# A change to a kernel

A Trainium2 kernel in raw Bass. Each change is traced through the code before it is run; then its result is given, and at the end why.

## The inputs

From the reference program:

~~~python
D_MODEL = 2048
BATCH = 1
SEQ = 256
DEPTH = 1
HEAD_DIM = 128
N_HEADS = D_MODEL // HEAD_DIM
MIX_W = N_HEADS * HEAD_DIM
A_HEADS = 3 * N_HEADS // 8
C_HEADS = N_HEADS // 4
B_HEADS = N_HEADS - A_HEADS - C_HEADS
A_W = A_HEADS * HEAD_DIM
B_W = B_HEADS * HEAD_DIM
C_W = C_HEADS * HEAD_DIM
DIL_PATTERNS = ((128, 1), (512, 4), (2048, 16))
BAND_BLK = 128
NSA_KV = 2
NSA_GROUP = B_HEADS // NSA_KV
KV_W = NSA_KV * HEAD_DIM
CMP_LEN = 32
CMP_STRIDE = 16
SLC_LEN = 64
SLC_TOPN = 8
NSA_WINDOW = 512
FORCE = 1e4
MOBA_BLK = 256
MOBA_TOPK = 3
GATHER_QBLK = 16
REL_BUCKETS = 32
REL_MAX_DIST = 1024
PEER_HEADS = 8
PEER_NKEYS = 128
PEER_EXPERTS = PEER_NKEYS * PEER_NKEYS
PEER_DQ = 256
PEER_TOPK = 16
PEER_TOKBLK = 128
PLE_DIM = 256
EPS = 1e-6
PROJ_SPLITS = (A_W, A_W, A_W, B_W, KV_W, KV_W, KV_W, KV_W, KV_W, KV_W, 3 * B_HEADS, C_W, C_W, C_W)
PROJ_COLS = sum(PROJ_SPLITS)
PROJ_BOUNDS = tuple(int(c) for c in np.cumsum(PROJ_SPLITS)[:-1])
_drawn_inputs = setup_inputs
def setup_inputs(seed: int = 0) -> dict:
    key = jax.random.key(seed)
    k = jax.random.split(key, 20)
    f32 = jnp.float32
    def nrm(kk, shape, scale):
        return jax.random.normal(kk, shape, f32) * scale
    return {
        'x': nrm(k[0], (BATCH, SEQ, D_MODEL), 1.0),
        'p': nrm(k[1], (DEPTH, BATCH, SEQ, PLE_DIM), 1.0),
        'ln_mix': 1.0 + nrm(k[2], (DEPTH, D_MODEL), 0.02),
        'w_in': nrm(k[3], (DEPTH, D_MODEL, PROJ_COLS), D_MODEL ** -0.5),
        'cmp_wk': nrm(k[4], (DEPTH, CMP_LEN, HEAD_DIM, HEAD_DIM), (CMP_LEN * HEAD_DIM) ** -0.5),
        'cmp_wv': nrm(k[5], (DEPTH, CMP_LEN, HEAD_DIM, HEAD_DIM), (CMP_LEN * HEAD_DIM) ** -0.5),
        'cmp_pos': nrm(k[6], (DEPTH, CMP_LEN, HEAD_DIM), 0.1),
        'out_norm': 1.0 + nrm(k[7], (DEPTH, MIX_W), 0.02),
        'w_out': nrm(k[8], (DEPTH, MIX_W, D_MODEL), MIX_W ** -0.5),
        'rel_bias': nrm(k[9], (REL_BUCKETS, N_HEADS), 0.5),
        'ln_ffn': 1.0 + nrm(k[10], (DEPTH, D_MODEL), 0.02),
        'peer_wq': nrm(k[11], (DEPTH, D_MODEL, PEER_HEADS * PEER_DQ), D_MODEL ** -0.5),
        'peer_keys': nrm(k[12], (DEPTH, PEER_HEADS, 2, PEER_NKEYS, PEER_DQ // 2), (PEER_DQ // 2) ** -0.5),
        'peer_u': nrm(k[13], (DEPTH, PEER_EXPERTS, D_MODEL), D_MODEL ** -0.5),
        'peer_v': nrm(k[14], (DEPTH, PEER_EXPERTS, D_MODEL), PEER_HEADS ** -0.5),
        'ln_ple': 1.0 + nrm(k[15], (DEPTH, D_MODEL), 0.02),
        'ple_gate': nrm(k[16], (DEPTH, D_MODEL, D_MODEL), D_MODEL ** -0.5),
        'ple_proj': nrm(k[17], (DEPTH, PLE_DIM, D_MODEL), PLE_DIM ** -0.5),
        'ln_final': 1.0 + nrm(k[18], (D_MODEL,), 0.02),
    }
def setup_inputs(seed=0):
    import zlib
    import numpy as np
    out = dict(_drawn_inputs(seed))
    spreads = {}
    factors = {'out_norm': 2.83, 'ln_ffn': 8.617, 'ln_ple': 64.0, 'ln_final': 8.126}
    for name, (base, spread) in spreads.items():
        noise = np.random.default_rng([zlib.crc32(name.encode()), seed]).standard_normal(out[name].shape)
        drawn = base * np.exp(spread * noise) if base else spread * noise
        out[name] = __import__('jax').numpy.asarray(drawn.astype(out[name].dtype))
    for name, factor in factors.items():
        out[name] = (out[name] * factor).astype(out[name].dtype)
    return out
~~~

## The kernel

This version passes the check below. Parts that the changes do not touch are left out, as marked.

~~~python
import math
import numpy as np
import concourse.bass as bass
from concourse import mybir
SEQ, D, HD = 256, 2048, 128
P = 128
TT = SEQ // P
KT = D // P
A_H, B_H, C_H, KV = 6, 6, 4, 2
NH = A_H + B_H + C_H
GROUP = B_H // KV
GATES = 3 * B_H
# ... lines 13 to 15 left out
PEER_H, NKEYS, TOPK = 8, 128, 16
# ... lines 17 to 44 left out
VGATH = 672
VDENSE = D - VGATH
VCOLS = [460, 458, 458]
VRING = 4
VROWS = 8
VBODY = 8
# ... lines 51 to 82 left out
        self.eng, self.sem, self.n, self.base = eng, sem, 0, 0
# ... lines 84 to 92 left out
        self.before, self.per_turn = self.n, per_turn
# ... lines 94 to 97 left out
def build(nc, x, p, ln_mix, w_in, cmp_wk, cmp_wv, cmp_pos, out_norm, w_out, rel_bias, ln_ffn, peer_wq,
          peer_keys, peer_u, ln_ple, ple_gate, ple_proj, ln_final, table, xt, gmix_in, v_gathered, v_dense, out):
# ... lines 100 to 102 left out
    size = {fp32: 4, f32r: 4, i32: 4, u32: 4}
    def at(name, offset, shape, dt=fp32):
        return nc.alloc_sbuf_tensor_at(name, shape, dt, offset=base + offset)
    def placer(start):
        cursor = [start]
        def place(name, shape, dt=fp32):
            o = cursor[0]
            cursor[0] += -(-int(np.prod(shape[1:])) * size[dt] // 32) * 32
            return at(name, o, shape, dt)
        return place, cursor
    KB = 1024
    hres = at("hres", 0, [P, TT, D])
    xn = at("xn", 16 * KB, [P, TT, D])
    xraw = at("xraw", 0, [P, KT, SEQ])
    xnt = at("xnt", 16 * KB, [P, KT, SEQ])
    xsq = at("xsq", 136 * KB, [P, KT, SEQ])
    rstdb = at("rstdb", 184 * KB, [P, SEQ])
    xpart = at("xpart", 186 * KB, [P, XP, XK // 2, SEQ])
    gain = at("gain", 32 * KB, [P, D])
    bias = at("bias", 16 * KB, [P, NH, RLEN])
    raw = [at(f"raw{r}", (40 + 8 * r) * KB, [P, CHUNK_K, CHUNK_C]) for r in range(RING)]
    whi = [at(f"whi{b}", (72 + 8 * b) * KB, [P, CHUNK_K, CHUNK_C], f32r) for b in range(2)]
    wlo = [at(f"wlo{b}", (88 + 8 * b) * KB, [P, CHUNK_K, CHUNK_C], f32r) for b in range(2)]
    xthi = at("xthi", 104 * KB, [P, KT, SEQ], f32r)
    xtlo = at("xtlo", 120 * KB, [P, KT, SEQ], f32r)
    pr = at("pr", 136 * KB, [P, UNITS, SEQ])
    o_att = 0
    sc = [at(f"sc{b}", o_att + b * 1536, [P, RLEN]) for b in range(2)]
    pb = [at(f"pb{b}", o_att + 3072 + b * 1536, [P, RLEN]) for b in range(3)]
    gatest = at("gatest", o_att + 3072, [GATES, SEQ])
    pts = [at(f"pts{b}", o_att + 7680 + b * 1536, [P, RLEN]) for b in range(2)]
    diag = [at(f"diag{b}", o_att + 10752 + b * 1024, [P, TT, P]) for b in range(2)]
    wcmp = [at("wk_cmp", 136 * KB, [P, CMP_LEN, HD]), at("wv_cmp", 172 * KB, [P, CMP_LEN, HD])]
    orms = at("orms", 184 * KB, [P, 3, SEQ])
    wqraw = [at(f"wqraw{r}", (40 + 4 * r) * KB, [P, WQ_K, CHUNK_C]) for r in range(6)] + \
        [at(f"wqraw{r}", (152 + 4 * (r - 6)) * KB, [P, WQ_K, CHUNK_C]) for r in range(6, WQ_RING)]
    xf = at("xf", 136 * KB, [P, KT, SEQ])
    fsq = [at(f"fsq{b}", (168 + 2 * b) * KB, [P, TT, CHUNK_C]) for b in range(4)]
    qt = at("qt", 64 * KB, [P, 4, 2, SEQ])
    keyst = at("keyst", 190 * KB, [P, 2 * PEER_H, NKEYS])
    scores = at("scores", 168 * KB, [P, TT * PEER_H, 2, NKEYS])
    keys = at("keys", 176 * KB, [P, 2 * PEER_H, HD])
    pproj = [at(f"pproj{k}", (160, 32)[k] * KB, [P, D]) for k in range(PLE // P)]
    pp_keep = at("pp_keep", 16 * KB, [P, TT, D])
    pp_made = at("pp_made", 56 * KB, [P, TT, D])
    ptile = at("ptile", 40 * KB, [P, TT, PLE])
    ptt = at("ptt", 42 * KB, [P, PLE // P, SEQ])
    spread = at("spread", 32 * KB, [P, TT, NKEYS, P])
    rows = [at(f"rows{r}", (96 + 8 * r) * KB, [P, D]) for r in range(GRING)]
    early_rows = rows[:5] + [at(f"early_rows{r}", (72 + 8 * (r - 5)) * KB, [P, D]) for r in range(5, GRING)]
    HOTS = [2, 4]
    o_spread = [190 * KB, 160 * KB]
    tsl = [at("tsl0", 198 * KB, [P, 3, P]), at("tsl1", 201 * KB, [P, 3, P])]
    hot1 = [[at(f"hot1_{t}_{b}", o_spread[t] + 2 * b * KB, [P, TOKB, NKEYS]) for b in range(HOTS[t])]
# ... lines 157 to 163 stand in the diff
    vrow += [at(f"vrow{r}", 160 * KB + 8 * VDENSE + 4 * VGATH * (r - 5), [P, VGATH]) for r in (5, 6)]
    chi = [at(f"chi{b}", 16 * KB + 20 * VGATH + b * KB, [P, TT, P], f32r) for b in range(2)]
    clo = [at(f"clo{b}", 176 * KB + 4 * VRING * VDENSE + b * KB, [P, TT, P], f32r) for b in range(2)]
    assert 8 * VDENSE + 8 * VGATH <= 16 * KB and 4 * VRING * VDENSE + 2 * KB <= 24 * KB and 20 * VGATH + 2 * KB <= 16 * KB
    pp = at("pp", 136 * KB, [P, TT, D])
    squares = at("squares", 160 * KB, [P, TT, D])
    sig = [at(f"sig{b}", (152 + 2 * b) * KB, [P, TT * CHUNK_C]) for b in range(2)]
    place, cursor = placer(172 * KB)
    wg = place("wg", [P, KT, GATES])
    wghi = place("wghi", [P, KT, GATES], f32r)
    wglo = place("wglo", [P, KT, GATES], f32r)
    tabl = place("tabl", [BUCKETS + 2, NH + RLEN])
    rvec = at("rvec", 152 * KB, [NH, RLEN])
    assert cursor[0] <= 184 * KB
    place, cursor = placer(188 * KB)
    vct = place("vct", [P, KV, NCMP])
    xcmp = place("xcmp", [P, 2, CMP_LEN, KV, NCMP])
    kct = place("kct", [P, KV, NCMP])
    gates = place("gates", [P, TT, GATES])
    ksb = place("ksb", [KV * NCMP, 2, HD])
    vcm = place("vcm", [P, KV, HD])
    assert cursor[0] <= 200 * KB, cursor[0]
    place, cursor = placer(184 * KB)
    s1 = place("s1", [P, 2, NKEYS])
    s2 = place("s2", [P, 2, NKEYS])
    cand = place("cand", [P, TOPK, TOPK])
    cand2 = place("cand2", [P, TOPK, TOPK])
    pick = place("pick", [P, 2, TOPK, TOPK])
    assert cursor[0] <= 190 * KB
    place, cursor = placer(200 * KB)
    ident = place("ident", [P, P])
    ones = place("ones", [P, P])
    posn = at("posn", 200 * KB + 1024, [CMP_LEN, HD])
    ongn = at("ongn", 200 * KB + 1536, [NH, HD])
    gainn = at("gainn", 200 * KB + 2048, [2 * KT, HD])
    vrow.append(at("vrow_last", cursor[0], [P, VGATH]))
    slot_idx = place("slot_idx", [P, 2, TT * SLOTS])
    top = place("top", [P, 2, TOPK])
    topi = place("topi", [P, 2, TOPK], u32)
    topf = place("topf", [P, 2, TOPK])
    best = place("best", [P, TOPK])
    bestj = place("bestj", [P, TOPK], u32)
    bidx = place("bidx", [P, 2, TOPK], u32)
    bidxf = place("bidxf", [P, 2, TOPK])
    slot_row = place("slot_row", [P, TT * SLOTS], i32)
    slot_coef = place("slot_coef", [P, TT * SLOTS])
    post = place("post", [P, CMP_LEN])
    ongt = place("ongt", [P, NH])
    valid = place("valid", [P, 1])
    ssq = place("ssq", [P, TT])
    rstd = place("rstd", [P, TT])
    negmax = [place(f"negmax{b}", [P, TT]) for b in range(2)]
    zsum = [place(f"zsum{b}", [P, TT]) for b in range(2)]
    rz = [place(f"rz{b}", [P, TT]) for b in range(2)]
    picked = place("picked", [P, 2, TOPK])
    nbest = place("nbest", [P, 1])
    iota = place("iota", [P, NKEYS])
# ... lines 221 to 228 left out
    vidx = [place(f"vidx{r}", [P, TT, VBODY // 2], i32) for r in range(2)]
# ... lines 230 to 232 left out
    bank = [banks[:, b, :] for b in range(8)]
    X_BANKS = [(4, 8), (0, 4)]
    iotap = bank[2][:, 0:NKEYS]
    v_blocks = [slice(sum(VCOLS[:b]), sum(VCOLS[:b + 1])) for b in range(VBLK)]
    xps = [banks[:, a:b, :].rearrange("p b c -> p (b c)") for a, b in X_BANKS]
    rsmall = nc.dram_tensor("bias_of_heads", (1, NH * RLEN), fp32, kind="Internal").ap()
    rdram = nc.dram_tensor("bias_by_distance", (P, NH * RLEN), fp32, kind="Internal").ap()
    ppdram = nc.dram_tensor("p_projected", (P, TT, D), fp32, kind="Internal").ap()
    def sem(name):
        return nc.alloc_semaphore(name)
    dve_step, pool_step = sem("dve_step"), sem("pool_step")
    const_ready = sem("const_ready")
    xt_in = [sem(f"x_transposed_in{p}") for p in range(XP)]
    xt_ss, half_lo = sem("xt_square_sums"), sem("first_half_low")
    xt_part = sem("xt_square_parts")
    x_in, small_in, keys_in = sem("x_in"), sem("small_in"), sem("keys_in")
    wg_in, wcmp_in, pproj_in = sem("wg_in"), sem("wcmp_in"), sem("pproj_in")
    gain_in = sem("gain_in")
    norms = ["mix", "ffn", "ple", "fin"]
    norm_sq = {n: sem(f"{n}_squared") for n in norms[:3]}
    norm_root = {n: sem(f"{n}_root") for n in norms[:3]}
    norm_done = {n: sem(f"{n}_normed") for n in norms}
    tr_done = {n: sem(f"{n}_transposed") for n in norms[1:3]}
    tr_hi = {n: sem(f"{n}_xthi") for n in norms[:3]}
    tr_lo = {n: sem(f"{n}_xtlo") for n in ("mix", "ple")}
    stages = ["in", "out", "wq", "gate"]
    landed = [sem(f"weights_landed{r}") for r in range(RING)]
    hi_ready = {s: sem(f"{s}_whi") for s in stages if s != "wq"}
    lo_ready = {s: sem(f"{s}_wlo") for s in stages if s != "wq"}
    wq_landed = landed + [sem(f"query_weights_landed{r}") for r in range(RING, WQ_RING)]
    mm_done = {s: sem(f"{s}_products") for s in stages}
    evac = {s: sem(f"{s}_evacuated") for s in stages}
    NG = {"in": UNITS * P // CHUNK_C, "out": D // CHUNK_C, "wq": D // CHUNK_C, "gate": D // CHUNK_C}
    TURNS_BEFORE = {s: sum(NG[t] // 2 for t in stages[:n]) for n, s in enumerate(stages)}
    small_tr, small_sb = sem("small_transposed"), sem("small_copied")
    r_mm, r_sb, r_out, bias_in = sem("r_mm"), sem("r_sb"), sem("r_out"), sem("bias_in")
    r_small = sem("r_small")
    gate_hi, gate_lo, gate_mm, gate_sig = sem("gate_hi"), sem("gate_lo"), sem("gate_mm"), sem("gate_sig")
    gate_tr, gate_sb, cmp_tr = sem("gates_transposed"), sem("gates_copied"), sem("cmp_values_transposed")
    xcmp_ready, cmp_mm, cmp_sb = sem("xcmp_ready"), sem("cmp_mm"), sem("cmp_sb")
    s_score, s_biased, s_prob, s_diag = sem("scores_ready"), sem("biased"), sem("probs"), sem("diag_ready")
    s_pt, s_pts, s_pv, s_ot = sem("probs_transposed"), sem("probs_t_copied"), sem("pv_done"), sem("head_out")
    sq_added = sem("squares_added")
    g_sq, g_sum, g_root, g_rstd = sem("group_squares"), sem("group_sums"), sem("group_root"), sem("group_rstd")
    y_ready, y_hi, y_lo = sem("y_ready"), sem("y_hi"), sem("y_lo")
    kt_mm, kt_sb, sc_mm, sc_sb = sem("keys_transposed"), sem("keys_copied"), sem("key_scores"), sem("key_scores_copied")
    routed, gate_exp = sem("expert_rows"), sem("gate_exp")
    s1_ready, s1_read, chosen, unpacked = sem("step_scores"), sem("step_scores_read"), sem("experts_chosen"), sem("choices_unpacked")
    pick_step, nbest_ready, x_copied = sem("pick_step"), sem("nbest_ready"), sem("x_in_psum")
    fetched = [sem(f"rows_fetched{r}") for r in range(GRING)]
    eaten = sem("rows_used")
    gelu_ready = sem("gelu_ready")
    tsl_mm, tsl_sb = [[sem(f"{n}{t}") for t in range(TT)] for n in ("slots_transposed", "slots_copied")]
    hot_dist, hot_unit = sem("hot_distances"), sem("hot_units")
# ... lines 287 to 293 stand in the diff
    U_FETCHES = PEER_H * TT * TOPK // GRING
    coef_ready, pp_out, pp_in, p_in = sem("coef_ready"), sem("pp_out"), sem("pp_in"), sem("p_in")
    pt2_mm, pt2_sb, pp_mm, pp_sb = sem("p_transposed"), sem("p_copied"), sem("pp_mm"), sem("pp_sb")
    ple_added, out_sem = sem("ple_added"), sem("out_written")
    fin_root, v_final, sums_added = sem("final_root"), sem("v_last_products"), sem("v_sums_added")
    ple_sq, gained, fin_done = sem("ple_squares"), sem("gain_applied"), [sem(f"final_half{h}") for h in range(2)]
    T_BLOCKS = (0, 1, 2, 3)
    FIRST_OVER_HOTS = (5, 6, 7)
    T_BANKS = [(6, 7), (2, 5)]
    CALLS = calls()
    NC_ = len(CALLS)
    CMP_PARTS = 4
    CALL_AT = {2 * AT_GROUP[VW // 2] + 2 + c: c for c in range(3 * B_H + A_H)}
    CALL_AT |= {2 * AT_GROUP[KCC // 2 + 1] + 1 + n: 3 * B_H + A_H + n for n in range(C_H)}
    IN_CHUNKS = 2 * NG["in"]
    GATE_AT, GATE_TR_AT, CMP_AT, CMP_TR_AT = 3, 5, (12, 13, 15, 17), (18, 19)
    CMP_LOAD_AT = (8, 10, 12, 14)
    LAST_B, LAST_A = 2 * AT_GROUP[VW // 2] + 1 + 3 * B_H, 2 * AT_GROUP[VW // 2] + 1 + 3 * B_H + A_H
    SQUARE_B_AT, SUM_AT = LAST_B + 3, (LAST_B + 4, LAST_A + 3)
    ROOT_AT, RECIP_AT, SCALE_AT = (LAST_B + 5, LAST_A + 4), (LAST_B + 6, LAST_A + 5), (LAST_B + 7, LAST_A + 6)
    HEAD_ORD = {}
    for c, call in enumerate(CALLS):
        if call[7]:
            HEAD_ORD[call[4]] = len(HEAD_ORD)
    LAST = {c: call[4] for c, call in enumerate(CALLS) if call[8]}
    GROUPS = [(0, A_H), (A_H + B_H, NH), (A_H, A_H + B_H)]
    Y_ORDER = (2, 0, 1)
    def heads(n, units):
        a, b = GROUPS[n]
        return pr[:, units[a]:units[a] + b - a, :]
    PEER_STEPS = TT * PEER_H
    PAIRS = PEER_STEPS // 2
    HALF = PAIRS // TT
    SPREADS = P // TOKB
    PER_STEP = SPREADS // PEER_H
    PICK_AT = 13
    V_TURNS = NKEYS // VBODY
    WIDE_TURNS = 3
    WIDE_BANKS = {"out": [(0, 1), (4, 5)], "gate": [(0, 1), (3, 4)]}
    def wide(chunk_tile):
        return chunk_tile[:, :, :].rearrange("p (a b) c -> p a (b c)", b=2)
    def group_sum(stage, g):
        n, h = divmod(g, 2)
        if n < WIDE_TURNS:
            a = WIDE_BANKS[stage][n % 2][0]
            return banks[:, a:a + TT, h * CHUNK_C:(h + 1) * CHUNK_C]
        return bank[WIDE_BANKS[stage][n % 2][h]][:, :].rearrange("p (t c) -> p t c", t=TT)
    def products_for(g):
        return RING * (g // 2 + 1) if g // 2 < WIDE_TURNS else 2 * g + 2
    def weights_of(stage):
        return {"in": w_in, "out": w_out, "wq": peer_wq, "gate": ple_gate}[stage]
    block = nc.Block()
    with block:
        @block.sync
        def _(sp):
# ... lines 349 to 351 left out
            def stream(stage, ngroups, after=None, between=None):
# ... lines 353 to 355 left out
                def turn(i, peeled, narrow=False):
                    for r in range(RING):
# ... lines 358 to 364 left out
                        if narrow:
                            sp.dma_start(raw[r][:, :, :], view[:, r % 2, :, bass.ds(col, CHUNK_C)])\
                                .then_inc(landed[r], 16)
                        else:
                            sp.dma_start(wide(raw[r]), wide_view[:, r, :, bass.ds(2 * i * CHUNK_C, 2 * CHUNK_C)])\
                                .then_inc(landed[r], 16)
                turn(0, True)
                if between:
                    between()
                if stage == "gate":
                    sp.wait_ge(clo_ready, NKEYS)
                    sp.wait_ge(pp_out, 16)
                    sp.dma_start(pp[:, :, :], ppdram).then_inc(pp_in, 16)
                for i in range(1, ngroups // 2):
                    turn(i, False, narrow=i >= WIDE_TURNS)
            for n in range(IN_CHUNKS):
                g, half, r = IN_ORDER[n // 2], n % 2, n % RING
                if n >= RING:
                    sp.wait_ge(lo_ready["in"], n - RING + 1)
                col = g * CHUNK_C + (GATES if g >= QC // 2 else 0)
                rows_ = slice(half * CHUNK_K * P, (half + 1) * CHUNK_K * P)
                sp.dma_start(raw[r][:, :, :], w_in[0, rows_, col:col + CHUNK_C].rearrange("(k q) c -> q k c", q=P))\
                    .then_inc(landed[r], 16)
                if n == 1:
                    sp.dma_start(wg[:, :, :], w_in[0, :, GATE_COL:GATE_COL + GATES].rearrange("(k q) c -> q k c", q=P))\
                        .then_inc(wg_in, 16)
                if n in CMP_LOAD_AT:
                    kv, part = divmod(CMP_LOAD_AT.index(n), 2)
                    ls = slice(part * CMP_LEN // 2, (part + 1) * CMP_LEN // 2)
                    if kv == 1 and part == 0:
                        sp.wait_ge(gate_mm, 1)
                    sp.dma_start(wcmp[kv][:, ls, :], (cmp_wk, cmp_wv)[kv][0, ls].rearrange("l d e -> d l e"))\
                        .then_inc(wcmp_in, 16)
            def x_once_more():
                sp.wait_ge(s_pv, NC_)
                for tt in range(TT):
                    sp.dma_start(hres[:, tt, :], x[0, tt * P:(tt + 1) * P, :]).then_inc(x_in, 16)
            stream("out", NG["out"], after="in", between=x_once_more)
            sp.wait_ge(s_biased, 2 * NC_)
            sp.dma_start(gain[:, :], ln_ffn[0:1, :].partition_broadcast(P)).then_inc(gain_in, 16)
            sp.wait_ge(y_lo, 3)
            sp.dma_start(keys[:, :, :], peer_keys[0].rearrange("h c k d -> k (h c) d")).then_inc(keys_in, 16)
            def pproj_load(k):
                sp.dma_start(pproj[k][:, :], ple_proj[0, k * P:(k + 1) * P, :]).then_inc(pproj_in, 16)
            pproj_load(0)
            wqview = peer_wq[0].rearrange("(r k q) c -> q r k c", q=P, k=WQ_K)
            for j in range(RING * NG["wq"]):
                g, r, slot = j // RING, j % RING, j % WQ_RING
                if j < RING:
                    sp.wait_ge(lo_ready["out"], 2 * NG["out"] - RING + r + 1)
                if j >= WQ_RING:
                    sp.wait_ge(mm_done["wq"], j - WQ_RING + 1)
                if j == WQ_RING + 3:
                    sp.wait_ge(norm_done["ffn"], 1 + 4 * TT)
                    pproj_load(1)
                sp.dma_start(wqraw[slot][:, :, :], wqview[:, r, :, g * CHUNK_C:(g + 1) * CHUNK_C])\
                    .then_inc(wq_landed[slot], 16)
            sp.wait_ge(norm_done["ffn"], 1 + 4 * TT)
            sp.wait_ge(mm_done["wq"], RING * NG["wq"])
# ... lines 424 to 445 stand in the diff
            for half in range(2):
                for tt in range(TT):
                    cols = slice(half * D // 2, (half + 1) * D // 2)
                    sp.wait_ge(fin_done[half], (tt + 1) * (half + 1))
                    sp.dma_start(out[0, tt * P:(tt + 1) * P, cols], xn[:, tt, cols]).then_inc(out_sem, 16)
            sp.wait_ge(out_sem, 16 * 2 * TT)
        @block.gpsimd
        def _(pool):
            pool.memset(ident[:, :], 0.0).then_inc(pool_step, 1)
            pool.memset(valid[:, :], 1.0).then_inc(pool_step, 1)
            pool.memset(ones[:, :], 1.0).then_inc(const_ready, 1)
            pool.iota(iota[:, :], [[1, NKEYS]], base=0, channel_multiplier=0,
                      allow_small_or_imprecise_dtypes=True).then_inc(const_ready, 1)
            pool.wait_ge(pool_step, 2)
            pool.affine_select(out=ident[:, :], in_=ident[:, :], compare_op=ALU.not_equal, fill=1.0, base=0,
                               pattern=[[-1, P]], channel_multiplier=1).then_inc(const_ready, 1)
            pool.affine_select(out=valid[:, :], in_=valid[:, :], compare_op=ALU.is_ge, fill=0.0,
                               base=-(CMP_LEN - 1), pattern=[[0, 1]], channel_multiplier=1).then_inc(const_ready, 1)
            pool.dma_start(tabl[:, NH:], table[:, NH:]).then_inc(small_in, 16)
            pool.dma_start(tabl[BUCKETS:, 0:NH], table[BUCKETS:, 0:NH]).then_inc(small_in, 16)
            pool.dma_start(tabl[0:BUCKETS, 0:NH], rel_bias).then_inc(small_in, 16)
            pool.dma_start(posn[:, :], cmp_pos[0]).then_inc(small_in, 16)
            pool.dma_start(ongn[:, :], out_norm[0].rearrange("(h d) -> h d", d=HD)).then_inc(small_in, 16)
            for n, g in enumerate((ln_ffn, ln_ple)):
                pool.dma_start(gainn[n * KT:(n + 1) * KT, :], g[0].rearrange("(k q) -> k q", q=P)).then_inc(small_in, 16)
            def split_first_lo(stage):
                pool.wait_ge(hi_ready[stage], 1)
                pool.tensor_tensor(wlo[0][:, :, :], raw[0][:, :, :], whi[0][:, :, :].bitcast(fp32), ALU.subtract)\
                    .then_inc(lo_ready[stage], 1)
            pool.wait_ge(r_sb, 1)
            pool.dma_start(rsmall.rearrange("o (h l) -> (o h) l", h=NH), rvec[:, :]).then_inc(r_small, 16)
            pool.wait_ge(r_small, 16)
            pool.dma_start(rdram, rsmall.broadcast_to([P, NH * RLEN])).then_inc(r_out, 16)
            pool.wait_ge(evac["in"], 2)
            pool.wait_ge(small_sb, 2)
            for kv, unit in ((0, KC), (1, VC)):
                for g in range(KV):
                    a = pr[:, unit + g, :]
                    win = bass.AP(tensor=a.tensor, offset=a.offset, ap=[a.ap[0], [1, CMP_LEN], [CMP_STRIDE, NCMP]])
                    pool.tensor_tensor(xcmp[:, kv, :, g, :], win, post[:, :, None].broadcast_to([P, CMP_LEN, NCMP]),
                                       ALU.add).then_inc(xcmp_ready, 1)
            pool.wait_ge(r_out, 16)
            pool.wait_ge(tr_lo["mix"], XP)
            pool.wait_ge(tr_hi["mix"], XP)
            shift, heads = [NH * RLEN - 1, P], [RLEN, NH]
            tile1 = bass.AP(tensor=rdram.tensor, offset=P - 1, ap=[shift, heads, [1, SEQ]])
            tile0 = bass.AP(tensor=rdram.tensor, offset=SEQ - 1, ap=[shift, heads, [1, P]])
            pool.wait_ge(evac["in"], 4)
            pool.dma_start(bias[:, :, P:RLEN], tile1).then_inc(bias_in, 16)
            pool.wait_ge(evac["in"], 6)
            pool.dma_start(bias[:, :, 0:P], tile0).then_inc(bias_in, 16)
            first_b, first_a = SQ_UNIT[GROUPS[2][0]], SQ_UNIT[GROUPS[0][0]]
            def add_units(into, other, n):
                return pool.tensor_tensor(pr[:, into:into + n, :], pr[:, into:into + n, :], pr[:, other:other + n, :],
# ... lines 500 to 526 left out
            def name_experts(s, b):
                slots = bass.ds(s * TOPK, TOPK)
# ... lines 529 to 534 left out
                ps.did(pool.tensor_scalar(bidxf[:, 0, :], picked[:, 0, :], float(NKEYS), None, ALU.mult))
# ... lines 536 to 543 left out
            def fetch(pairs, peeled, last=False, ring=rows):
                for b in range(2):
# ... lines 546 to 548 left out
                    for k in range(TOPK):
# ... lines 550 to 554 left out
                        pool.indirect_dma_start(dst[:, :], None, peer_u[0],
                                                bass.IndirectOffsetOnAxis(ap=expert[b][:, k:k + 1], axis=0))\
# ... lines 557 to 577 left out
            def v_index(i, half):
                pool.tensor_copy(vidx[half][:, :, :], by_tile[:, :, bass.ds(VBODY * i + half * VBODY // 2, VBODY // 2)])\
                    .then_inc(vidx_ready, 1)
            def v_fetch(i, half, first=False, last=False):
                idx, count = vidx[half], VBODY // 2
                c0 = VBODY * i + half * count
                pool.wait_ge(vidx_ready, 2 * i + half + 1)
                pool.nop(nofuse=True)
                for j in range(TT * count):
# ... lines 587 to 592 left out
                    pool.indirect_dma_start(vrow[j][:, :], None, v_gathered,
                                            bass.IndirectOffsetOnAxis(ap=idx[:, j % TT, j // TT:j // TT + 1], axis=0))\
# ... lines 595 to 598 left out
            def weigh_hots(i, m):
# ... lines 600 to 602 left out
                pool.tensor_tensor(hot2[1][m][:, :, :], hot2[1][m][:, :, :],
                                   tsl[1][:, 2, bass.ds(TOKB * q, TOKB)][:, :, None].broadcast_to([P, TOKB, NKEYS]),
# ... lines 605 to 620 left out
            pool.wait_ge(clo_ready, NKEYS)
# ... lines 622 to 629 left out
        def _(act):
# ... lines 631 to 789 left out
            def take_scores(g):
                act.wait_ge(sc_mm, g + 1)
                for tt in range(TT):
                    act.activation(scores[:, tt * PEER_H + g, :, :],
                                   bank[2 + g % 2][:, 2 * tt * NKEYS:2 * (tt + 1) * NKEYS].rearrange("p (c k) -> p c k", c=2),
# ... lines 795 to 802 left out
            def step_scores(s, peeled):
                if not peeled:
                    act.wait_ge(s1_read, 4 * s)
                act.copy(s1[:, :, :], scores[:, bass.ds(s, 1), :, :].rearrange("p o c k -> p (o c) k"))\
# ... lines 807 to 862 left out
            def take_spread(tt, q, m):
                act.wait_ge(spread_mm[tt], q + 1)
                act.copy(spread[:, tt, :, bass.ds(TOKB * q, TOKB)].rearrange("p i t -> p t i"),
                         bank[SPREAD_BANK[m % HOTS[tt]]][:, :].rearrange("p (t i) -> p t i", t=TOKB)).then_inc(spread_sb[tt], 1)
            def tile0_hots(q, m, peeled):
                if not (peeled and m < 2):
                    act.wait_ge(spread_mm[0], q - 1)
                h = [hot1[0][m % 2], hot2[0][m % 2]]
                for c in range(2):
                    for a in range(TOKB):
                        act.activation(h[c][:, a, :], iota[:, :], ACT.Abs, scale=-1.0,
                                       bias=tsl[0][:, c, bass.ds(TOKB * q + a, 1)]).then_inc(hot_dist, 1)
                act.wait_ge(hot_dist, 2 * TOKB * (q + 1))
                act.activation(h[1][:, :, :], h[1][:, :, :], ACT.Relu, scale=-1.0, bias=ones[:, 0:1])\
                    .then_inc(hot_unit, 1)
                act.activation(h[0][:, :, :], h[0][:, :, :], ACT.Relu, scale=-1.0, bias=ones[:, 0:1])\
                    .then_inc(hot_ready, 1)
                act.wait_ge(hot_unit, q + 1)
                for a in range(TOKB):
                    act.activation(h[1][:, a, :], h[1][:, a, :], ACT.Copy,
                                   scale=tsl[0][:, 2, bass.ds(TOKB * q + a, 1)]).then_inc(hot_ready, 1)
            def peer(i, spreading, last, first=False):
                for b in range(2):
                    if b == 0 or not last:
                        route_exp(i + b, 1 - b, False)
                    if not last:
                        step_scores(2 * i + b + 2, False)
                    if spreading:
                        q = (2 * (i - HALF) + b) * PER_STEP
                        for m in range(PER_STEP):
                            tile0_hots(q + m, m, first and b == 0)
                            if m >= 1:
                                take_spread(0, q + m - 1, m - 1)
                        take_spread(0, q + PER_STEP - 1, PER_STEP - 1)
                    gelu(i, b)
            with act.Fori(2, HALF) as i:
                peer(i, False, False)
            act.wait_ge(tsl_mm[0], 1)
            act.copy(tsl[0][:, :, :], bank[5][:, 0:3 * P].rearrange("p (a t) -> p a t", a=3)).then_inc(tsl_sb[0], 1)
            act.wait_ge(pp_sb, 8 + TT)
            act.wait_ge(tsl_sb[0], 1)
            peer(HALF, True, False, first=True)
            with act.Fori(HALF + 1, PAIRS - 1) as i:
                peer(i, True, False)
            peer(PAIRS - 1, True, True)
            act.wait_ge(tsl_mm[1], 1)
            act.copy(tsl[1][:, :, :], bank[5][:, 0:3 * P].rearrange("p (a t) -> p a t", a=3)).then_inc(tsl_sb[1], 1)
            with act.Fori(0, SPREADS // 4) as i:
                for m in range(4):
                    take_spread(1, 4 * i + m, m)
            act.wait_ge(spread_sb[1], SPREADS)
            def v_halves(i, r, peeled=False):
                c = VBODY * i + r
                if peeled and r == 0:
                    act.wait_ge(pp_out, 16)
                if not (peeled and r < 2):
# ... lines 919 to 925 stand in the diff
            for r in range(VBODY):
                v_halves(0, r, True)
            with act.Fori(1, V_TURNS) as i:
                for r in range(VBODY):
                    v_halves(i, r)
            act.wait_ge(clo_ready, NKEYS)
            for r in range(2):
                split_hi("gate", 0, r, True)
            act.wait_ge(small_sb, 3)
            for n, blk in enumerate(T_BLOCKS):
                for j in range(2):
                    act.wait_ge(tr_done["ple"], 2 * n + j + 1)
                    for u in range(2):
                        k = 4 * blk + 2 * j + u
                        act.activation(xthi[:, k, :], bank[T_BANKS[n % 2][j]][:, u * SEQ:(u + 1) * SEQ], ACT.Copy,
                                       scale=gaint[:, 1, k:k + 1]).then_inc(tr_hi["ple"], 1)
            act.wait_ge(v_used, TT * SLOTS)
            act.wait_ge(sums_added, TT * VBLK)
            for tt in range(TT):
                act.activation(squares[:, tt, :], hres[:, tt, :], ACT.Square, accum_out=ssq[:, tt:tt + 1])\
                    .then_inc(norm_sq["ple"], 1)
            act.wait_ge(norm_root["ple"], 1)
            act.activation(rstd[:, :], ssq[:, :], ACT.Sqrt).then_inc(norm_root["ple"], 1)
            act.wait_ge(norm_done["ple"], 1)
            def group_squares(group):
                cols = bass.ds(group * CHUNK_C, CHUNK_C)
                for tt in range(TT):
                    act.activation(squares[:, tt, cols], hres[:, tt, cols], ACT.Square,
                                   accum_out=ssqs[:, tt, bass.ds(group, 1)]).then_inc(ple_sq, 1)
            def sigmoid_out(group, parity):
                act.wait_ge(mm_done["gate"], products_for(group))
                first = isinstance(group, int) and group == 0
                if not first:
                    act.wait_ge(ple_added, group)
                for tt in range(TT):
                    cols = slice(tt * CHUNK_C, (tt + 1) * CHUNK_C)
                    act.activation(sig[parity][:, cols], group_sum("gate", group)[:, tt, :], ACT.Sigmoid, scale=rstd[:, tt:tt + 1])\
                        .then_inc(evac["gate"], 1)
                if not first:
                    group_squares(group - 1)
            for j in range(2, 2 * NG["gate"]):
                split_hi("gate", j // RING, j % RING, j < RING)
                if j >= 5 and j % RING in (1, 2):
                    g = 2 * (j // RING - 1) + j % RING - 1
                    sigmoid_out(g, g % 2)
            sigmoid_out(NG["gate"] - 2, 0)
            sigmoid_out(NG["gate"] - 1, 1)
            act.activation(zsum[0][:, 0:1], ones[:, 0:1], ACT.Sqrt)
            act.wait_ge(ple_added, NG["gate"])
            group_squares(NG["gate"] - 1)
            act.wait_ge(fin_root, 1)
            act.activation(rstd[:, :], ssq[:, :], ACT.Sqrt).then_inc(fin_root, 1)
            act.wait_ge(norm_done["fin"], 1)
            act.wait_ge(gained, NG["gate"] - 1)
# ... lines 980 to 982 left out
        def _(dve):
# ... lines 984 to 1152 left out
            def add_mixer(group, parity):
# ... lines 1154 to 1156 left out
                cols = bass.ds(group * CHUNK_C, CHUNK_C)
# ... lines 1158 to 1210 left out
            def tile1_hots(i, m, peeled):
# ... lines 1212 to 1214 left out
                for c, hot in ((1, hot2[1][m]), (0, hot1[1][m])):
                    dve.tensor_tensor(hot[:, :, :], iotap[:, None, :].broadcast_to([P, TOKB, NKEYS]),
                                      tsl[1][:, c, bass.ds(TOKB * q, TOKB)][:, :, None]
                                      .broadcast_to([P, TOKB, NKEYS]), ALU.is_equal).then_inc(hot2_ready, 1)
            def coefficients(s, b):
# ... lines 1220 to 1223 left out
                dve.scalar_tensor_tensor(out=slot_coef[:, bass.ds(s * TOPK, TOPK)], in0=gel[b][:, :],
# ... lines 1225 to 1298 left out
            def use_v_row(i, r, tt, peeled):
                n = TT * r + tt
                dve.wait_ge(fetched[n % VROWS], 16 * (U_FETCHES + TT * VBODY // VROWS * i + n // VROWS + 1))
                if not (peeled and r == 0):
                    dve.wait_ge(v_used, TT * VBODY * i + n - TT + 1)
                dve.scalar_tensor_tensor(out=hres[:, tt, 0:VGATH], in0=vrow[n % VROWS][:, :],
                                         scalar=slot_coef[:, bass.ds(VBODY * i + r + tt * SLOTS, 1)],
                                         in1=hres[:, tt, 0:VGATH], op0=ALU.mult, op1=ALU.add).then_inc(v_used, 1)
            def v_lows(i, r, peeled=False):
                c = VBODY * i + r
# ... lines 1309 to 1311 left out
                dve.tensor_tensor(clo[r % 2][:, :, :], spread[:, :, bass.ds(c, 1), :].rearrange("p a o t -> p a (o t)"),
# ... lines 1313 to 1315 left out
                dve.tensor_tensor(vlo[r % VRING][:, :], vraw[r % VRING][:, :], vhi[r % 2][:, :].bitcast(fp32),
                                  ALU.subtract).then_inc(vlo_ready, 1)
                use_v_row(i, r, 1, peeled)
            for r in range(VBODY):
                v_lows(0, r, True)
            with dve.Fori(1, V_TURNS) as i:
                for r in range(VBODY):
                    v_lows(i, r)
            for b in range(VBLK):
                for tt in range(TT):
                    dve.wait_ge(v_final, TT * b + tt + 1)
                    cols = hres[:, tt, VGATH + v_blocks[b].start:VGATH + v_blocks[b].stop]
# ... lines 1328 to 1343 left out
            def add_ple(group, parity):
                dve.wait_ge(evac["gate"], TT * group + TT)
                cols = bass.ds(group * CHUNK_C, CHUNK_C)
# ... lines 1347 to 1385 left out
        def _(pe):
# ... lines 1387 to 1629 left out
            def key_scores(g):
# ... lines 1631 to 1635 left out
                for tt in range(TT):
                    for c in range(2):
                        last = pe.matmul(bank[2 + g % 2][:, (2 * tt + c) * NKEYS:(2 * tt + c + 1) * NKEYS],
# ... lines 1639 to 1705 left out
            def v_products(i, r, first=False):
                c = VBODY * i + r
# ... lines 1708 to 1718 left out
                for tt in range(TT):
                    for b in range(VBLK):
                        dst, cols = v_block(tt, b)
                        last = pe.matmul(dst, chi[r % 2][:, tt, :], vlo[r % VRING][:, cols], start=False, stop=False,
                                         skip_group_check=True)
                last.then_inc(v_lo_mm, 1)
            pe.wait_ge(spread_sb[1], SPREADS)
            for r in range(VBODY):
                v_products(0, r, first=r == 0)
            with pe.Fori(1, V_TURNS - 1) as i:
                for r in range(VBODY):
                    v_products(i, r)
            for r in range(VBODY - 1):
                v_products(V_TURNS - 1, r)
            pe.wait_ge(vhi_ready, NKEYS)
            pe.wait_ge(clo_ready, NKEYS)
            pe.wait_ge(vlo_ready, NKEYS)
            r = VBODY - 1
            for b in range(VBLK):
                for tt in range(TT):
                    dst, cols = v_block(tt, b)
                    for n, (x, v) in enumerate(((chi, vhi[r % 2]), (clo, vhi[r % 2]), (chi, vlo[r % VRING]))):
                        last = pe.matmul(dst, x[r % 2][:, tt, :], v[:, cols], start=False, stop=n == 2,
                                         skip_group_check=True)
                    last.then_inc(v_final, 1)
            for n, blk in enumerate(T_BLOCKS):
                if n == 0:
                    pe.wait_ge(v_used, TT * SLOTS)
                else:
                    pe.wait_ge(sums_added, TT * n)
                if n >= 2:
                    pe.wait_ge(tr_lo["ple"], 4 * (n - 1))
                for j in range(2):
                    for u in range(2):
                        k = 4 * blk + 2 * j + u
                        for tt in range(TT):
                            last = pe.transpose(bank[T_BANKS[n % 2][j]][:, u * SEQ + tt * P:u * SEQ + (tt + 1) * P],
                                                hres[:, tt, k * P:(k + 1) * P], ident[:, :])
                    last.then_inc(tr_done["ple"], 1)
            pe.wait_ge(sums_added, TT * VBLK)
            pe.wait_ge(tr_lo["ple"], KT // 2)
            for i in range(WIDE_TURNS):
                for r in range(RING):
                    wide_chunk("gate", i, r)
            for r in range(RING):
                chunk("gate", WIDE_TURNS, r)
NAMES = ["x", "p", "ln_mix", "w_in", "cmp_wk", "cmp_wv", "cmp_pos", "out_norm", "w_out", "rel_bias", "ln_ffn",
         "peer_wq", "peer_keys", "peer_u", "ln_ple", "ple_gate", "ple_proj", "ln_final"]
def kernel(**inputs):
    import concourse.bacc as bacc
    from concourse.bass_utils import run_bass_kernel_spmd as run
    nc = bacc.Bacc("TRN2", target_bir_lowering=False, num_devices=1)
    arrays, args = {}, []
    for name in NAMES:
        a = np.ascontiguousarray(inputs[name])
        arrays[f"{name}_dram"] = a
        args.append(nc.dram_tensor(f"{name}_dram", a.shape, mybir.dt.from_np(a.dtype), kind="ExternalInput").ap())
    arrays["table_dram"] = bias_table()
# ... lines 1777 to 1784 stand in the diff
    args.append(nc.dram_tensor("out_dram", (1, SEQ, D), mybir.dt.float32, kind="ExternalOutput").ap())
    build(nc, *args)
    r = run(nc, [arrays], core_ids=[0])
    return r.results[0]["out_dram"]
~~~

## The check

Each version is built for the chip and then run in the instruction-level simulator with its race detector on. The run must end, and the outputs must be finite and agree with the reference within bounds. A version can fail by a data race, a semaphore race, a deadlock, NaN or inf, wrong values, a read of memory that it has not written, or a refusal by the build. The simulator fills memory that was never written with NaN and refuses most reads of bytes that still belong to an earlier tile.

## Change 1, to the kernel above

~~~diff
--- before.py
+++ after.py
@@ -157,7 +157,8 @@
             for t in range(TT)]
     hot2 = [[at(f"hot2_{t}_{b}", o_spread[t] + 2 * (HOTS[t] + b) * KB, [P, TOKB, NKEYS]) for b in range(HOTS[t])]
             for t in range(TT)]
-    vraw = [at(f"vraw{r}", 176 * KB + 4 * VDENSE * r, [P, VDENSE]) for r in range(VRING)]
+    vpair = [at(f"vpair{b}", 176 * KB + 8 * VDENSE * b, [P, 2 * VDENSE]) for b in range(VRING // 2)]
+    vraw = [vpair[r // 2][:, r % 2 * VDENSE:(r % 2 + 1) * VDENSE] for r in range(VRING)]
     vlo = [at(f"vlo{r}", 176 * KB + 4 * VDENSE * r, [P, VDENSE], f32r) for r in range(VRING)]
     vhi = [at(f"vhi{b}", 160 * KB + 4 * VDENSE * b, [P, VDENSE], f32r) for b in range(2)]
     vrow = [at(f"vrow{r}", 16 * KB + 4 * VGATH * r, [P, VGATH]) for r in range(5)]
@@ -287,7 +288,7 @@
     hot_ready, weighted = sem("tile0_one_hots"), sem("tile1_weighted_one_hots")
     hot2_ready = sem("tile1_one_hots")
     spread_mm, spread_sb = [[sem(f"{n}{t}") for t in range(TT)] for n in ("spread_products", "spread_copied")]
-    v_landed = [sem(f"v_landed{r}") for r in range(VRING)]
+    v_landed = [sem(f"v_pair_landed{b}") for b in range(VRING // 2)]
     chi_ready, clo_ready, vhi_ready, vlo_ready = sem("chi_ready"), sem("clo_ready"), sem("vhi_ready"), sem("vlo_ready")
     v_hi_mm, v_lo_mm = sem("v_hi_products"), sem("v_lo_products")
     vidx_ready, v_used = sem("vidx_ready"), sem("v_rows_used")
@@ -424,22 +425,21 @@
             sp.dma_start(ptile[:, :, :], p[0, 0].rearrange("(t q) c -> q t c", q=P)).then_inc(p_in, 16)
             sp.wait_ge(routed, PEER_STEPS)
             sp.wait_ge(spread_sb[0], SPREADS)
-            vview = v_dense.rearrange("(c q) d -> q c d", q=P)
-            def v_load(c, r):
-                sp.dma_start(vraw[r % VRING][:, :], vview[:, bass.ds(c, 1), :]
-                             .rearrange("q o d -> q (o d)")).then_inc(v_landed[r % VRING], 16)
-            for c in range(VBODY):
+            def v_load(n, b):
+                sp.dma_start(vpair[b][:, :], v_dense[bass.ds(n, 1), :, :].rearrange("o q d -> q (o d)"))\
+                    .then_inc(v_landed[b], 16)
+            for c in range(0, VBODY, 2):
                 if c >= VRING:
-                    sp.wait_ge(v_lo_mm, c - VRING + 1)
-                v_load(c, c)
-                if c == VRING - 1:
+                    sp.wait_ge(v_lo_mm, c + 2 - VRING)
+                v_load(c // 2, c // 2 % 2)
+                if c == VRING - 2:
                     sp.wait_ge(pp_sb, 8 + TT)
                     sp.wait_ge(eaten, PEER_STEPS * TOPK)
                     sp.dma_start(ppdram, pp_keep[:, :, :]).then_inc(pp_out, 16)
             with sp.Fori(1, V_TURNS) as i:
-                for r in range(VBODY):
-                    sp.wait_ge(v_lo_mm, VBODY * i + r - VRING + 1)
-                    v_load(VBODY * i + r, r)
+                for c in range(0, VBODY, 2):
+                    sp.wait_ge(v_lo_mm, VBODY * i + c + 2 - VRING)
+                    v_load(VBODY // 2 * i + c // 2, c // 2 % 2)
             sp.wait_ge(clo_ready, NKEYS - VRING)
             stream("gate", NG["gate"])
             sp.dma_start(gain[:, :], ln_final[None, :].partition_broadcast(P)).then_inc(gain_in, 16)
@@ -919,7 +919,8 @@
                     act.wait_ge(v_lo_mm, c - 1)
                 act.copy(chi[r % 2][:, :, :], spread[:, :, bass.ds(c, 1), :].rearrange("p a o t -> p a (o t)"))\
                     .then_inc(chi_ready, 1)
-                act.wait_ge(v_landed[r % VRING], 16 * (VBODY // VRING * i + r // VRING + 1))
+                if r % 2 == 0:
+                    act.wait_ge(v_landed[r // 2 % 2], 16 * (VBODY // VRING * i + r // VRING + 1))
                 if not (peeled and r < 2):
                     act.wait_ge(v_hi_mm, c - 1)
                 act.copy(vhi[r % 2][:, :], vraw[r % VRING][:, :]).then_inc(vhi_ready, 1)
@@ -1777,8 +1778,9 @@
     args.append(nc.dram_tensor("table_dram", arrays["table_dram"].shape, mybir.dt.float32, kind="ExternalInput").ap())
     xt = inputs["x"][0].T.reshape(KT, P, SEQ).transpose(1, 0, 2)
     v = inputs["peer_v"][0]
+    v_pairs = v[:, VGATH:].reshape(NKEYS // 2, 2, P, VDENSE).transpose(0, 2, 1, 3).reshape(NKEYS // 2, P, 2 * VDENSE)
     for name, a in (("xt", xt), ("ln_mix_by_partition", inputs["ln_mix"].reshape(KT, P).T),
-                    ("peer_v_gathered", v[:, :VGATH]), ("peer_v_dense", v[:, VGATH:])):
+                    ("peer_v_gathered", v[:, :VGATH]), ("peer_v_dense", v_pairs)):
         arrays[f"{name}_dram"] = np.ascontiguousarray(a)
         args.append(nc.dram_tensor(f"{name}_dram", arrays[f"{name}_dram"].shape, mybir.dt.float32,
                                    kind="ExternalInput").ap())
~~~

### Trace

1. The hunks, in order.
- Hunk 1: `vraw` becomes four column views of two tensors `vpair[b]`, shape `[P, 2 * VDENSE]`, at `176 * KB + 8 * VDENSE * b`; `vlo` is unchanged.
- Hunk 2: `v_landed` goes from four semaphores to two.
- Hunk 3: SP's `v_load(n, b)` loads one pair per DMA; the waits on `v_lo_mm` become `c + 2 - VRING`; the `ppdram` store moves to `c == VRING - 2`.
- Hunk 4: ACT waits on `v_landed[r // 2 % 2]` only for even `r`.
- Hunk 5: the host reshapes `v[:, VGATH:]` into `v_pairs`, shape `(64, 128, 2 * VDENSE)`.

2. Bytes. VDENSE = 2048 − 672 = 1376 = 460 + 458 + 458; one row is 5504 bytes. `vpair[0]` covers 176 KB + 0 to 11008, `vpair[1]` 11008 to 22016. The view `vraw[r]` starts at 11008·(r // 2) + 5504·(r % 2): 0, 5504, 11008, 16512. These equal the offsets 5504·r of `vlo[r]`, so each `vlo[r]` still lies exactly over `vraw[r]`. `clo` starts at `4 * VRING * VDENSE` = 22016, where `vpair[1]` ends. The footprint does not grow.

3. Is the new `vraw[r]` a legal operand? It is now a slice, indexed again as `vraw[r % VRING][:, :]` in ACT's copy and DVE's subtract. `bank = [banks[:, b, :] ...]` followed by `bank[2][:, 0:NKEYS]` uses that form on a sliced view. The slice is fp32 in SBUF, contiguous, dim 0 is the partition, and the start 5504 is a multiple of 4. Other uses of `vraw` in lines left out cannot be seen.

4. Host layout. Old row c at partition q was dense row 128c + q, from `"(c q) d -> q c d"`. `reshape(64, 2, 128, 1376)` gives element (n, j, q) = row (2n + j)·128 + q. The transpose gives (n, q, j, d), and the last reshape puts j = 0 in columns 0 to 1375 and j = 1 in 1376 to 2751. Pair n thus holds c = 2n in the first half and c = 2n + 1 in the second. 64·2·128 = 16384 rows, the count of experts. `VDENSE` and `NKEYS` are module constants, visible in `kernel`.

5. Does row c reach the slot its readers use? Readers take `vraw[r % VRING]` for c = 8i + r. SP sends pair n = 4i + c // 2 into `vpair[c // 2 % 2]`. For r = 0, 1: pair 4i, `vpair[0]`, slots 0, 1. For r = 2, 3: `vpair[1]`, slots 2, 3. For r = 4, 5: pair 4i + 2, `vpair[0]`, slots 0, 1. For r = 6, 7: slots 2, 3. V_TURNS = 16; the last load is n = 60 + 3 = 63, inside the 64 pairs. The mapping matches on every trip.

6. The DMA. The source `v_dense[bass.ds(n, 1), :, :].rearrange("o q d -> q (o d)")` groups a size-1 dim with d, giving `[128, 2752]`, the shape of `vpair[b][:, :]`. ACT's `scores[:, bass.ds(s, 1), :, :].rearrange("p o c k -> p (o c) k")` groups a dynamic size-1 dim too; here the dynamic dim is the leading DRAM one and not adjacent to d, which with extent 1 adds only an offset. Both sides are fp32, so no cast is asked of the SP queue. Each partition is one run of 11008 bytes, 128 partitions over 16 engines, far from the descriptor limit.

7. Counts of `v_landed[b]`. Each pair tensor is loaded twice per turn, so after load m (from 0) it stands at 16(m + 1). ACT waits `16 * (2i + r // 4 + 1)`. Turn 0: r = 0 waits `v_landed[0]` ≥ 16, r = 2 `v_landed[1]` ≥ 16, r = 4 `v_landed[0]` ≥ 32, r = 6 `v_landed[1]` ≥ 32. Turn 7, r = 4: 16·16 = 256, and pair 30 is the sixteenth load into `vpair[0]`. Turn 15, r = 6: 512 = 32 loads. All values are reached.

8. Can two DMAs on one semaphore fill a wait together? The Trainium skill, DMA: Bandwidth & Descriptors, warns that two DMAs in flight on one semaphore can satisfy a wait early. Pair n + 2 is issued after `v_lo_mm` ≥ 2n + 2, the low products of rows 2n and 2n + 1. Those read `vlo`, which DVE forms from `vhi`, which ACT copies after its wait on `v_landed` for pair n. Pair n has therefore landed and been waited for before the next increment of that semaphore is issued.

9. Odd rows lose their wait. ACT's copy of row c + 1 follows, on the same queue, the wait made at even row c, and the one DMA carried both halves; the full 16 means all data landed. DVE's read of `vraw` for row c + 1 also reads `vhi[r % 2]`, so it must follow ACT's copy; its waits are in lines left out and unchanged. The peeled turn keeps the wait too, since `r % 2 == 0` does not depend on `peeled`.

10. Overwrite of a slot. Pair n (rows 2n, 2n + 1) replaces rows 2n − 4 and 2n − 3. `v_lo_mm` rises by one per row in `last.then_inc(v_lo_mm, 1)`, so row 2n − 3 is consumed at 2n − 2. The wait with c = 2n is c + 2 − 4 = 2n − 2. Prologue: c = 4 waits 2, c = 6 waits 4. Turn 1, c = 0: 6, row 5 done. Turn 15, c = 6: 124, row 123 done, and `v_lo_mm` reaches 127. That point follows PE's read of `vlo`, DVE's write of it and ACT's read of `vraw`, so both halves are free.

11. Does the later wait form a cycle? Pair 2 needs low products of row 1. PE's printed low matmuls use `chi[r % 2]` and `vlo[r % VRING]` of the same row. ACT's waits for row 1 are skipped in the peeled turn, and generally ask `v_lo_mm` and `v_hi_mm` ≥ c − 1, earlier rows only. Nothing for row c + 1 depends on a load beyond its own pair; PE's waits in lines left out are not visible. While SP waits for rows 0 and 1, rows 2 and 3 are already loaded.

12. The `ppdram` store. `c == VRING - 2` = 2 is in `range(0, 8, 2)`, so the store is issued once, after rows 0 to 3 are issued, the same position as before, behind the same waits on `pp_sb` and `eaten`. ACT's `wait_ge(pp_out, 16)` is met before SP's first wait on `v_lo_mm`.

13. First write and tail. The first two loads cover the same 22016 bytes, behind the unchanged waits on `routed` and `spread_sb[0]`. After the loop SP waits `clo_ready` ≥ 124 and streams the gate weights into `raw` at 40 KB onward, outside `vpair`.

14. Weighing. No fault follows from the printed lines: bytes, layout, counts and slot order agree. The riskiest new access is the pair load overwriting two live slots, closed by `sp.wait_ge(v_lo_mm, VBODY * i + c + 2 - VRING)`. The remaining doubt is the builder's handling of the new rearrange and the waits left out. The forecast is a pass.

Verdict before the run: it passes the check (chance of passing: 90 in 100).

### Result

The version passed the check. It also gave the right result on a Trainium2 chip.

## Why change 1 passed

A near version read memory that it had not written, or went out of bounds:

~~~text
RuntimeError: Attempt to read data for sbuf tensor vraw0_131 (id: 88) accessed memory that's potentially conflicting with
  - vpair0_135 (line 105, 
~~~

From that version to this one:

~~~diff
--- before.py
+++ after.py
@@ -158,6 +158,6 @@
     hot2 = [[at(f"hot2_{t}_{b}", o_spread[t] + 2 * (HOTS[t] + b) * KB, [P, TOKB, NKEYS]) for b in range(HOTS[t])]
             for t in range(TT)]
-    vraw = [at(f"vraw{r}", 176 * KB + 4 * VDENSE * r, [P, VDENSE]) for r in range(VRING)]
     vpair = [at(f"vpair{b}", 176 * KB + 8 * VDENSE * b, [P, 2 * VDENSE]) for b in range(VRING // 2)]
+    vraw = [vpair[r // 2][:, r % 2 * VDENSE:(r % 2 + 1) * VDENSE] for r in range(VRING)]
     vlo = [at(f"vlo{r}", 176 * KB + 4 * VDENSE * r, [P, VDENSE], f32r) for r in range(VRING)]
     vhi = [at(f"vhi{b}", 160 * KB + 4 * VDENSE * b, [P, VDENSE], f32r) for b in range(2)]
~~~

The change makes one DMA fill two ring slots, written under the tensor name `vpair[b]`. The place most exposed is the name under which those bytes are read back. The line `vraw = [vpair[r // 2][:, r % 2 * VDENSE:(r % 2 + 1) * VDENSE] ...]` makes each `vraw[r]` a view of `vpair`, so ACT's `act.copy(vhi[r % 2][:, :], vraw[r % VRING][:, :])` and DVE's subtract read the tensor that the DMA wrote.

The near version kept `vraw{r}` as separate tensors at `176 * KB + 4 * VDENSE * r`. `vraw0` covers bytes 0 to 5504 of that range, and `vpair0` covers 0 to 11008. No printed line writes `vraw0` once `v_load` targets `vpair`, so the message refuses a read of `vraw0_131` as conflicting with `vpair0_135`. The reader is likely ACT's copy of row 0; the message does not name it. The message suggests the rule, without stating it: in the simulator most reads, this one among them, must use the tensor that last wrote the bytes. The original kernel met it because `v_load` wrote `vraw` directly. The addresses are equal in both versions, so the near version likely reads the right bytes on a chip; not run.

Slot reuse is held by `sp.wait_ge(v_lo_mm, VBODY * i + c + 2 - VRING)`: pair n waits for 2n − 2, when row 2n − 3 is consumed.

The trace in hindsight. Steps 1 and 3 noted that `vraw` is now a view of `vpair`, and step 5 matched each load to its readers; step 10 closed the overwrite. The trace never asked what a separate `vraw` tensor over the same bytes would do, so it did not name the view as the protecting line. Step 12 ends with a false sentence: the `ppdram` store is issued before SP's first wait on `v_lo_mm`, but nothing makes SP wait for its completion before it reaches that wait, so `wait_ge(pp_out, 16)` may be met after SP has reached it; since the store does not depend on `v_lo_mm`, no cycle follows. Steps 3, 9 and 11 rested on left-out lines, as did step 8's chain from PE to ACT. Step 6 guessed that the builder accepts `"o q d -> q (o d)"`. The build and the pass settle that guess and the left-out waits for this run.

To carry over. When one DMA is widened to fill several buffers through a new, larger tensor, check that every reader reaches those bytes through a view of that tensor and not through an older tensor placed at the same address. Also raise the reuse wait to cover the last buffer the load overwrites.
